# A change to a kernel

A Trainium2 kernel in Tile. Each change is traced through the code before it is run; then its result is given, and at the end why.

## The inputs

From the reference program:

~~~python
D_MODEL = 1024
BATCH = 1
SEQ = 1024
DEPTH = 1
DEC_BATCH = 8
DEC_SEQ = 8
PAST_LEN = 4096
PAGE_SIZE = 128
N_HEADS = 16
N_KV_HEADS = 4
HEAD_DIM = 64
Q_PER_KV = N_HEADS // N_KV_HEADS
ATTN_WIDTH = N_HEADS * HEAD_DIM
KV_WIDTH = N_KV_HEADS * HEAD_DIM
WINDOW = 128
BLOCK = 128
SSM_WIDTH = D_MODEL // 2
SSM_GROUP = 16
SSM_GROUPS = SSM_WIDTH // SSM_GROUP
SSM_STATE = 64
DT_MIN = 1e-3
DT_MAX = 1e-1
D_FF = 2816
IN_WIDTH = ATTN_WIDTH + 2 * KV_WIDTH + SSM_WIDTH + 2 * D_MODEL
SPLIT_POINTS = (
    ATTN_WIDTH,
    ATTN_WIDTH + KV_WIDTH,
    ATTN_WIDTH + 2 * KV_WIDTH,
    ATTN_WIDTH + 2 * KV_WIDTH + SSM_WIDTH,
    ATTN_WIDTH + 2 * KV_WIDTH + SSM_WIDTH + D_MODEL,
)
RMS_EPS = 1e-6
NEG_BIG = -1e30
kernel_name = 'hybrid_swa_sink_s5_macaron_step'
~~~

The reference program's inputs, by name, type and shape:

~~~text
x_prompt: float32 [1, 1024, 1024]
x_sample: float32 [8, 8, 1024]
cache_k_win: float32 [1, 8, 128, 4, 64]
cache_v_win: float32 [1, 8, 128, 4, 64]
state_ssm_re: float32 [1, 8, 32, 64]
state_ssm_im: float32 [1, 8, 32, 64]
ffn_a_norm: float32 [1, 1024]
ffn_a_gate: float32 [1, 1024, 2816]
ffn_a_up: float32 [1, 1024, 2816]
ffn_a_down: float32 [1, 2816, 1024]
mix_norm: float32 [1, 1024]
w_in: float32 [1, 1024, 4096]
attn_sinks: float32 [1, 16]
ssm_lambda_re: float32 [1, 32, 64]
ssm_lambda_im: float32 [1, 32, 64]
ssm_log_dt: float32 [1, 32]
ssm_b_re: float32 [1, 32, 64, 16]
ssm_b_im: float32 [1, 32, 64, 16]
ssm_c_re: float32 [1, 32, 16, 64]
ssm_c_im: float32 [1, 32, 16, 64]
ssm_d: float32 [1, 512]
glu_a: float32 [1, 512, 1024]
glu_b: float32 [1, 512, 1024]
w_out: float32 [1, 1024, 1024]
ffn_b_norm: float32 [1, 1024]
ffn_b_gate: float32 [1, 1024, 2816]
ffn_b_up: float32 [1, 1024, 2816]
ffn_b_down: float32 [1, 2816, 1024]
final_norm: float32 [1024]
~~~

## The kernel

This version passes the check below. Parts that the changes do not touch are left out, as marked.

~~~python
import math
from contextlib import ExitStack
import concourse.bass as bass
import concourse.tile as tile
from concourse import mybir
F32 = mybir.dt.float32
F32R = mybir.dt.float32r
AF = mybir.ActivationFunctionType
OP = mybir.AluOpType
D = 1024
KC = 8
QC = 272
HC = 2 * QC
CH = {0: (0, 384), 1: (384, 384), 2: (768, 320), 10: (0, QC), 11: (QC, QC), 12: (2 * QC, QC), 13: (3 * QC, QC)}
CP, CQ = (0, 1, 2), (10, 11, 12, 13)
NFF = 22
T = 1088
NB = 43
NG = 32
PI2 = 2.0 * math.pi
C14 = round(PI2 * 2 ** 14) / 2 ** 14
MAG = 1.5 * 2 ** 23
M14 = 1.5 * 2 ** 9
EULER = 2.7182817459106445
ECORR = 1.0 - math.log(2.7182817459106445)
PIC = 3.1415925
SINP = (-0.16666666663888147, 0.00833333276964552, -0.00019841086748891826, 2.7536476959619314e-06, -2.408051997348688e-08)
COSP = (-0.4999999999987348, 0.04166666662974876, -0.0013888887143655312, 2.4801285575157165e-05, -2.7533740469382463e-07,
        2.002749730920881e-09)
C_ID, C_SW, C_IO, C_SG, C_NS, C_PM, C_N1 = 0, 128, 256, 384, 385, 386, 388
M_P, M_SC, M_SN, M_SEL, C_N2 = 0, 384, 512, 1024, 1088
NEG = -8e30
def constants():
    import numpy as np
    p = np.arange(128)
    c1 = np.zeros((128, C_N1), np.float32)
    c1[:, C_ID:C_ID + 128] = np.eye(128)
    c1[p, C_SW + (p + 64) % 128] = 1.0
    c1[:, C_IO:C_IO + 128] = np.arange(128)
    c1[:, C_SG] = np.where(p < 64, -1.0, 1.0)
    c1[:, C_NS] = -c1[:, C_SG]
    par = (p // 16) % 2
    c1[:, C_PM] = par == 0
    c1[:, C_PM + 1] = par == 1
    c2 = np.zeros((128, C_N2), np.float32)
    x = np.arange(384)
    c2[:, M_P:M_P + 384] = np.where((x >= p[:, None]) & (x <= p[:, None] + 128), 0.0, NEG)
    t = p % 8
    c2[:, M_SC:M_SC + 128] = np.where(p[None, :] >= t[:, None], 0.0, NEG)
    b, bb, j = np.meshgrid(np.arange(8), np.arange(8), np.arange(8), indexing="ij")
    ok = (b == bb)[None] & (j[None] <= t[:, None, None, None])
    c2[:, M_SN:M_SN + 512] = np.where(ok, 0.0, NEG).reshape(128, 512)
    g, pr, tt = p // 32, (p // 8) % 2, p % 8
    c2[p, M_SEL + g * 16 + pr * 8 + tt] = 1.0
    return c1, c2
class Kern:
    def __init__(s, ctx, tc, a, o):
        s.ctx, s.tc, s.nc, s.a, s.o = ctx, tc, tc.nc, a, o
        E = ctx.enter_context
        s.cst = E(tc.tile_pool(name="cst", bufs=1))
        s.per = E(tc.tile_pool(name="per", bufs=1))
        s.psum = E(tc.tile_pool(name="psum", bufs=1, space=bass.MemoryType.PSUM))
        s.dram = E(tc.tile_pool(name="dram", bufs=1, space=bass.MemoryType.DRAM))
        E(tc.manual_schedule())
        s.hh, s.hl = {}, {}
# ... lines 66 to 71 stand in the diff
    def bank(s, tag, name):
        return s.psum.tile([128, 512], F32, tag=tag, bufs={"d": 3, "a": 2, "b": 2, "m": 1}[tag], name=name)
    def B(s, shape, name, dt=F32R):
        return s.per.tile(shape, dt, tag="B", bufs=NB, name=name)
    def t(s, name, n=408):
        return s.per.tile([128, n], F32, tag="t", bufs=6, name=name)
    def sm(s, shape, name, dt=F32):
        return s.per.tile(shape, dt, tag="s", bufs=5, name=name)
    def small(s, shape, name, bufs=1):
        return s.per.tile(shape, F32, tag="sm_" + name, bufs=bufs, name=name)
    def dr(s, shape, name):
        return s.dram.tile(shape, F32, name=name)
    def split(s, raw, hi, lo, eng=None):
        s.nc.scalar.activation(hi, raw, AF.Copy)
        (eng or s.nc.vector).tensor_sub(lo, raw, hi.bitcast(F32))
    def mm3(s, ps, ops, every=8, more=False):
        n = 3 * len(ops)
        i = 0
        for wh, wl, xh, xl in ops:
            for w, x in ((wh, xh), (wh, xl), (wl, xh)):
                s.nc.tensor.matmul(ps, w, x, start=i == 0 and not more, stop=i == n - 1, skip_group_check=more)
                i += 1
                if i % every == 0 and i < n:
# ... lines 95 to 107 stand in the diff
    def consts(s):
        nc = s.nc
        s.c1 = s.cst.tile([128, C_N1], F32, name="c1")
        nc.scalar.dma_start(s.c1[:, C_ID:C_ID + 128], s.a["c1"][:, C_ID:C_ID + 128])
        one = s.cst.tile([128, 1], F32, name="one")
        nc.vector.memset(one, 0.0)
        nc.scalar.activation(one, one, AF.Silu)
        s.id = s.c1[:, C_ID:C_ID + 128]
        s.sgn = s.c1[:, C_SG:C_SG + 1]
        s.gains = s.cst.tile([128, 4, KC], F32, name="gains")
        s.grow = s.sm([32, 128], "grow")
        for i, n in enumerate(("ffn_a_norm", "mix_norm", "ffn_b_norm", "final_norm")):
            g = s.a[n] if n == "final_norm" else s.a[n][0]
            nc.scalar.dma_start(s.grow[8 * i:8 * i + 8, :], g.rearrange("(k p) -> k p", p=128))
        s.mhalf = s.cst.tile([128, 5], F32, name="mhalf")
        nc.vector.memset(s.mhalf, -0.5)
        s.ones = s.cst.tile([128, 1], F32, name="ones")
        nc.vector.memset(s.ones, 1.0)
    def rstd_of(s, c, ms, ph):
        r = s.small([128, 3], "rstd", 2)
        s.nc.gpsimd.tensor_tensor(r, ms, s.mhalf[:, 0:3], op=OP.pow)
        return r
    def spread(s, c, r, ph):
        ps = s.bank("m", f"rbc{ph}_{c}")
        for i, m in s.tiles_of(c):
            s.nc.tensor.transpose(ps[:, i * 128:i * 128 + m], r[:m, i:i + 1].to_broadcast([m, 128]), s.id[:m, :m])
        return ps
    def h_of(s, c, k, rbc, g, eng=None):
        o, n = CH[c]
        if k not in s.hh:
            s.hh[k], s.hl[k] = s.B([128, T], f"hh{k}"), s.B([128, T], f"hl{k}")
        t = s.t(f"hraw{g}_{c}_{k}")
        s.nc.vector.scalar_tensor_tensor(t[:, :n], s.x[k][:, o:o + n], s.gains[:, g, k:k + 1], rbc[:, :n], op0=OP.mult, op1=OP.mult)
        s.split(t[:, :n], s.hh[k][:, o:o + n], s.hl[k][:, o:o + n], eng or s.nc.gpsimd)
    def hsplit(s, sub, op, raw, eng):
        hi, lo = s.B([128, 4, QC], f"{op}h{sub}"), s.B([128, 4, QC], f"{op}l{sub}")
        s.split(raw, hi, lo, eng)
        s.hop[sub, op] = hi, lo
    def hop_steps(s, sub, R):
        V = s.nc.vector
        t = {}
        def get(k):
            return t[k] if k in t else R[k]
        def sum(n, a, b, into):
            def f():
                x = s.B([128, 4, QC], f"{n}raw{sub}", F32) if into is None else get(into)
                V.tensor_sub(x, get(a), get(b))
                t[n] = x
            return f
        def hi(n, k):
            def f():
                s.hop[sub, n] = s.B([128, 4, QC], f"{n}h{sub}"), s.B([128, 4, QC], f"{n}l{sub}")
                s.nc.scalar.activation(s.hop[sub, n][0], get(k), AF.Copy)
            return f
        def lo(n, k):
            def f():
                V.tensor_sub(s.hop[sub, n][1], get(k), s.hop[sub, n][0].bitcast(F32))
                s.hopl.add((sub, n))
            return f
        return [sum("t1", (1, 0), (0, 0), (0, 0)), sum("t2", (1, 1), "t1", None), hi("t2", "t2"), sum("t3", (1, 1), (1, 0), (1, 0)),
                lo("t2", "t2"), hi("t1", "t1"), sum("t4", (0, 1), "t2", "t2"), lo("t1", "t1"), hi("t3", "t3"), hi("t4", "t4"), lo("t3", "t3"),
                lo("t4", "t4")]
    def need_op(s, sub, op):
        while (sub, op) not in s.hop or op[0] == "t" and (sub, op) not in s.hopl:
            if s.pending:
                s.pop()
            else:
                s.low.pop(0)()
        return s.hop[sub, op]
    def quarters(s, sub):
        return {(e, i): s.B([128, 4, QC], f"raw{e}{i}_{sub}", F32) for e in range(2) for i in range(2)}
    def normed(s, c):
        sub, e = divmod(c - 10, 2)
        o = CH[c][0]
        if e == 0:
            s.R = s.quarters(sub)
        R = s.R
        def raw(k, rbc):
            s.nc.vector.scalar_tensor_tensor(R[e, k // 4][:, k % 4, :], s.x[k][:, o:o + QC], s.gains[:, 2, k:k + 1], rbc[:, :QC], op0=OP.mult, op1=OP.mult)
        s.pending += s.norm_steps(c, "o", 2, raw)
        if sub and e:
            def spill():
                s.x_spill()
                s.x = {}
            s.pending.append(spill)
        s.pending += [lambda: s.hsplit(sub, f"b1{e + 1}", R[e, 0], s.nc.vector), lambda: s.hsplit(sub, f"b2{e + 1}", R[e, 1], s.nc.vector)]
        if e:
            s.low += s.hop_steps(sub, R)
    def start(s, g):
        nc = s.nc
        V, A, TE, P = nc.vector, nc.scalar, nc.tensor, nc.gpsimd
        xt, w, wr = {}, {}, {}
        def load(i):
            m = 128 if i < 8 else 64
            t = s.B([128, D], f"xt{i}", F32)
            src = s.a["x_prompt"][0, i * 128:(i + 1) * 128, :] if i < 8 else s.a["x_sample"].rearrange("b t d -> (b t) d")
            nc.sync.dma_start(t[:m], src)
            xt[i] = t, m
        def wload(j):
            st = {}
            for n in ("gate", "up"):
                s.wtile(s.a[f"ffn_a_{n}"][0, :, j * 128:(j + 1) * 128], f"{n}c{j}", st, n)
                wr[j, n] = st[n]
                w[j, n] = s.B([128, KC, 128], f"{n}c{j}h"), s.B([128, KC, 128], f"{n}c{j}l")
        def whi(j, n, i):
            q = slice(4 * i, 4 * i + 4)
            A.activation(w[j, n][0][:, q], wr[j, n][:, q], AF.Copy)
        def wlo(j, n, i):
            q = slice(4 * i, 4 * i + 4)
            V.tensor_sub(w[j, n][1][:, q], wr[j, n][:, q], w[j, n][0][:, q].bitcast(F32))
        for i in range(3):
            load(i)
        wload(0)
        load(3)
        load(4)
        wload(1)
        for i in range(5, 9):
            load(i)
        nc.sync.dma_start(s.c1[:, C_SW:], s.a["c1"][:, C_SW:])
        X = [s.B([128, 2, HC], f"x0_{q}", F32) for q in range(4)]
        Y = {}
        ssq = [s.small([128, 2, 4], f"sqx{i}") for i in range(3)]
        ms = [s.small([128, 4], f"msx{i}") for i in range(3)]
        grp = {i: (0, i) if i < 3 else (1, i - 3) if i < 5 else (2, i - 5) for i in range(9)}
        for q in range(3):
            V.memset(ssq[q], 0.5)
        def stats(i):
            t, m = xt[i]
            q, n = grp[i]
            j1, j2 = s.sm([128, 512], f"junk{i}"), s.sm([128, 512], f"junka{i}")
            V.scalar_tensor_tensor(j1[:m], t[:m, 0:512], 1.0, t[:m, 0:512], op0=OP.mult, op1=OP.mult, accum_out=ssq[q][:m, 0, n:n + 1])
            A.activation(j2[:m], t[:m, 512:1024], AF.Square, accum_out=ssq[q][:m, 1, n:n + 1])
        def rstd(q):
            V.tensor_add(ms[q], ssq[q][:, 0, :], ssq[q][:, 1, :])
            V.tensor_scalar(ms[q], ms[q], 1.0 / D, 1e-6, op0=OP.mult, op1=OP.add)
            P.tensor_tensor(ms[q], ms[q], s.mhalf[:, 0:4], op=OP.pow)
        def tr(ps, c, i, k):
            t, m = xt[i]
            TE.transpose(ps[:, c:c + m], t[:m, k * 128:(k + 1) * 128], s.id[:m, :m])
        T0 = {(0, 0): 0, (0, 1): 2, (1, 0): 4, (1, 1): 6}
        rb, R, bt = {}, {}, {}
        def bc(sub, e):
            i0 = T0[sub, e]
            ps = s.bank("m", f"rbp{sub}{e}")
            for i in range(i0, min(i0 + 3, 9)):
                q, n = grp[i]
                m = xt[i][1]
                TE.transpose(ps[:, (i - i0) * 128:(i - i0) * 128 + m], ms[q][:m, n:n + 1].to_broadcast([m, 128]), s.id[:m, :m])
            o = sub * HC + e * QC - i0 * 128
            rb[sub, e] = ps[:, o:o + QC]
        def raw(sub, e, k):
            if (sub, e, k // 4) not in R:
                R[sub, e, k // 4] = s.B([128, 4, QC], f"raw{e}{k // 4}_{sub}", F32) if sub == 0 else Y[e, k // 4]
            r = R[sub, e, k // 4]
            x = X[k // 2][:, k % 2, e * QC:(e + 1) * QC] if sub == 0 else r[:, k % 4, :]
            V.scalar_tensor_tensor(r[:, k % 4, :], x, s.gains[:, 0, k:k + 1], rb[sub, e], op0=OP.mult, op1=OP.mult)
        def hilo(sub, e, k, n, lo):
            op = f"b{k // 4 + 1}{e + 1}"
            if (sub, op) not in s.hop:
                s.hop[sub, op] = s.B([128, 4, QC], f"{op}h{sub}"), s.B([128, 4, QC], f"{op}l{sub}")
            h, l = (t[:, k % 4:k % 4 + n, :] for t in s.hop[sub, op])
            r = R[sub, e, k // 4][:, k % 4:k % 4 + n, :]
            if lo:
                V.tensor_sub(l, r, h.bitcast(F32))
            else:
                A.activation(h, r, AF.Copy)
        def spill(sub, q):
            d = s.xd
            if sub == 0:
                nc.sync.dma_start(d[2 * q:2 * q + 2, :, 0:HC].rearrange("k p t -> p k t"), X[q])
            else:
                e, i = divmod(q, 2)
                nc.sync.dma_start(d[4 * i:4 * i + 4, :, HC + e * QC:HC + (e + 1) * QC].rearrange("k p t -> p k t"), Y[e, i])
        def xcopy(k, c0, ps, eng):
            n = ps.shape[1]
            while n:
# ... lines 284 to 327 left out
        def hstep(sub, i):
            if sub not in hs:
                hs[sub] = s.hop_steps(sub, {(e, i): R[sub, e, i] for e in range(2) for i in range(2)})
# ... lines 331 to 334 left out
        def put(p, k, f, *args):
            todo.setdefault((p, k), []).append(lambda: f(*args))
        def puts(where, steps):
            steps = list(steps)
            for p, k, n in where:
                for _ in range(n):
                    put(p, k, *steps.pop(0))
            assert not steps
        def feed(sub, e):
            r, h, l = [(raw, sub, e, k) for k in range(KC)], [(hilo, sub, e, 2 * k, 2, False) for k in range(4)], [(hilo, sub, e, 2 * k, 2, True) for k in range(4)]
            return [r[0], r[1], h[0], r[2], r[3], l[0], h[1], r[4], r[5], l[1], h[2], r[6], r[7], l[2], h[3], l[3]]
        raw(0, 0, 0)
        hilo(0, 0, 0, 1, False)
        wlo(0, "gate", 0)
        hilo(0, 0, 0, 1, True)
        wlo(0, "up", 0)
        raw(0, 0, 1)
        for k in range(1, KC):
            put(0, k - 1, hilo, 0, 0, k, 1, False)
            if k + 1 < KC:
                put(0, k - 1, raw, 0, 0, k + 1)
            put(0, k - 1, hilo, 0, 0, k, 1, True)
        puts([(0, 1, 1), (0, 2, 1), (0, 5, 1), (0, 6, 1), (1, 0, 1), (1, 1, 1)], [(whi, j, n, i) for j, i in ((0, 1), (1, 0), (1, 1)) for n in ("gate", "up")])
        puts([(0, 2, 1), (0, 3, 1), (0, 6, 1), (0, 7, 1), (1, 2, 1), (1, 3, 1)], [(wlo, j, n, i) for j, i in ((0, 1), (1, 0), (1, 1)) for n in ("gate", "up")])
        puts([(0, 2, 1), (0, 3, 1), (0, 4, 1), (0, 5, 1)], [(tr34, h) for h in (3, 0, 1, 2)])
        puts([(0, 6, 1), (0, 7, 1)], [(xc34, k) for k in (6, 7)])
        puts([(0, 7, 1), (1, 0, 1), (1, 1, 1)], [(stats, 3), (stats, 4), (rstd, 1)])
        puts([(1, k, 1) for k in range(6)], [(xc34, k) for k in range(6)])
        put(1, 4, bc, 0, 1)
        puts([(1, 5, 3), (1, 6, 4), (1, 7, 3), (2, 0, 2), (2, 1, 2), (2, 2, 1), (2, 3, 1)], feed(0, 1))
        puts([(2, q, 1) for q in range(4)], [(spill, 0, q) for q in range(4)])
        for k in range(KC):
            put(2, k, tr5, k)
            put(2 + (k + 1) // 8, (k + 1) % 8, xc5, k)
        puts([(2, 5, 2), (3, 1, 2)], [(spill, 1, q) for q in (0, 2, 1, 3)])
        puts([(2, 4, 1), (2, 5, 1), (2, 6, 1), (2, 7, 1), (3, 0, 1)], [(stats, i) for i in range(5, 9)] + [(rstd, 2)])
        puts([(2, 3, 1), (2, 5, 1), (2, 6, 1), (4, 2, 1), (4, 5, 2), (5, 1, 1), (5, 3, 1), (5, 4, 2), (6, 1, 1), (6, 4, 1)], [(hstep, 0, i) for i in range(12)])
        put(3, 2, bc, 1, 0)
        puts([(3, 4, 3), (3, 5, 4), (3, 6, 3), (3, 7, 4), (4, 0, 1), (4, 1, 1)], feed(1, 0))
        put(4, 0, g.load)
        put(4, 1, bc, 1, 1)
        puts([(4, 3, 3), (4, 4, 4), (4, 6, 3), (5, 0, 4), (5, 2, 2)], feed(1, 1))
        puts([(6, 0, 1), (6, 2, 1), (6, 3, 1), (6, 5, 1), (7, 0, 1), (7, 2, 1)], [(hstep, 1, i) for i in range(6)])
        puts([(6, 6, 1), (6, 7, 1), (7, 1, 1), (7, 3, 1), (7, 4, 1), (7, 6, 1), (7, 7, 1)], [(nextp,)] * 7)
        s.pending += [lambda i=i: hstep(1, i) for i in (7, 6, 8, 10, 9, 11)]
        def before(p, k):
            for f in todo.get((p, k), ()):
                f()
        for _ in s.plain("a", w, hid, before):
            pass
        for _ in prep:
            pass
    def sq_add(s, c, m, ph):
        nc = s.nc
        o, n = CH[c]
        if m == 0:
            s.sq[c] = s.t(f"sqsum{ph}_{c}")
            nc.scalar.activation(s.sq[c][:, :n], s.x[m][:, o:o + n], AF.Square)
            return
        t = s.t(f"sqt{ph}_{c}_{m}")
        nc.scalar.activation(t[:, :n], s.x[m][:, o:o + n], AF.Square)
        s.sq_flush()
        s.sqp = c, n, t
    def sq_flush(s):
        if s.sqp:
            c, n, t = s.sqp
            s.nc.vector.tensor_add(s.sq[c][:, :n], s.sq[c][:, :n], t[:, :n])
            s.sqp = None
    def norm_steps(s, c, ph, g, raw=None):
        nc = s.nc
        st = {}
        sq = s.sq[c]
        def one():
            ps = s.bank("m", f"ssp{ph}_{c}")
            for i, m in s.tiles_of(c):
                nc.tensor.matmul(ps[:m, i:i + 1], sq[:, i * 128:i * 128 + m], s.ones, start=True, stop=True)
            ms = s.small([128, 3], "ms", 2)
            for i, m in s.tiles_of(c):
                if m < 128:
                    nc.vector.memset(ms[:, i:i + 1], 1.0)
                nc.vector.tensor_scalar(ms[:m, i:i + 1], ps[:m, i:i + 1], 1.0 / D, 1e-6, op0=OP.mult, op1=OP.add)
            st["r"] = s.rstd_of(c, ms, ph)
        def two():
            st["rbc"] = s.spread(c, st["r"], ph)
        def h(k):
# ... lines 420 to 426 stand in the diff
    def wtile(s, src, name, st, key):
        r = s.B([128, KC, 128], "r" + name, F32)
        s.nc.sync.dma_start(r, src.rearrange("(k p) f -> p k f", p=128))
        st[key] = r
    def wsplit(s, st, key, shape, name, eng=None):
        hi, lo = s.B(shape, name + "h"), s.B(shape, name + "l")
        s.split(st[key], hi, lo, eng)
        st[key] = hi, lo
    def hops(s, w, c, w2=None):
        o, n = CH[c]
        h, l = w
# ... lines 438 to 447 stand in the diff
                        for ps, n in ((pg, "gate"), (pu, "up")):
                            wh, wl = (t[:, k, :] for t in w[j, n])
                            for i, (l, r) in enumerate(((wh, xh), (wl, xh), (wh, xl))):
# ... lines 451 to 457 stand in the diff
                    h = hid[j][:, o:o + QC]
                    s.nc.scalar.activation(h, pg[:, :QC], AF.Silu)
                    s.nc.vector.tensor_mul(h, h, pu[:, :QC])
                    if e:
                        s.nc.gpsimd.dma_start(s.hd[j, :, sub * HC:(sub + 1) * HC], hid[j][:, sub * HC:(sub + 1) * HC])
                    p += 1
            del s.hop[sub, "b12"]
    def plain_unit(s, ph):
        w, wr, hid = {}, {}, {}
        class U:
            long = True
            def load(u):
                s.hop, s.hopl = {}, set()
                u.more(0)
            def more(u, j):
                st = {}
                for n in ("gate", "up"):
                    s.wtile(s.a[f"ffn_{ph}_{n}"][0, :, j * 128:(j + 1) * 128], f"{n}c{ph}{j}", st, n)
                    wr[j, n] = st[n]
            def split(u, j, n, i):
                if not i:
                    w[j, n] = s.B([128, KC, 128], f"{n}c{ph}{j}h"), s.B([128, KC, 128], f"{n}c{ph}{j}l")
                q = slice(4 * i, 4 * i + 4)
                h, l = w[j, n]
                s.split(wr[j, n][:, q], h[:, q], l[:, q])
            def prep(u):
                for i in range(2):
# ... lines 485 to 501 stand in the diff
        steps = []
        for n in range(N):
            steps += [("P1", n)] + ([("D", n - 1)] if n else []) + [(k, n) for k in ("P6", "P5", "P27")]
        steps.append(("D", N - 1))
        made = {"P1": ("a11",), "D": ("a22", "s4"), "P6": ("s2",), "P5": ("s1",), "P27": ("s3", "a12")}
        def load(n):
            if n >= N:
                return
            j = units[n][0][0]
            st_ = {}
            for w in ("gate", "up"):
                s.wtile(s.a[f"ffn_{ph}_{w}"][0, :, j * 128:(j + 1) * 128], f"{w}{ph}{j}_{n}", st_, w)
            raw[n] = st_["gate"], st_["up"]
        def sums(kind, n):
            g, u = raw[n][:2]
            if kind == "P6":
                s1 = s.sm([128, 4, 128], f"s1{ph}{n}")
                V.tensor_add(s1, u[:, 0:4], u[:, 4:8])
                V.tensor_sub(u[:, 0:4], g[:, 0:4], u[:, 0:4])
                V.tensor_sub(g[:, 0:4], s1, g[:, 0:4])
                raw[n] = g, u, s1
            if kind == "D":
                V.tensor_sub(g[:, 4:8], g[:, 4:8], g[:, 0:4])
        def source(name, n):
            g, u = raw[n][:2]
            return {"a11": g[:, 0:4], "s2": g[:, 0:4], "a12": g[:, 4:8], "s4": g[:, 4:8], "s3": u[:, 0:4], "a22": u[:, 4:8],
                    "s1": raw[n][2] if len(raw[n]) > 2 else None}[name]
        def tasks(i):
            out = []
            if 0 <= i < len(steps):
                k2, n2 = steps[i]
                for name in made[k2]:
                    def hi(name=name, n=n2):
                        w = s.B([128, 2, 4, 128], f"{name}{ph}{n}")
                        A.activation(w[:, 0], source(name, n), AF.Copy)
                        ops[n, name] = w
                    def lo(name=name, n=n2):
                        w = ops[n, name]
                        V.tensor_sub(w[:, 1], source(name, n), w[:, 0].bitcast(F32))
                    out += [hi, lo]
            if i + 1 < len(steps):
                kind, n = steps[i + 1]
                if kind in ("P6", "D"):
                    out.append(lambda: sums(kind, n))
            return out
        def prod(ps, n, a, sub, b, more):
            w = ops[n, a]
            bh, bl = s.need_op(sub, b)
            yield from s.mm3(ps[:, :QC], [(w[:, 0, k, :], w[:, 1, k, :], bh[:, k, :], bl[:, k, :]) for k in range(4)], 6, more)
        def half(j, sub):
            if j not in hid:
                hid[j] = s.B([128, T], f"hid{ph}{j}", F32)
            o = sub * HC
            return hid[j][:, o:o + QC], hid[j][:, o + QC:o + HC]
        def p1(n, e):
            j, sub = units[n][e]
            x = s.bank("ab"[n % 2], f"X{ph}{j}_{sub}")
            h1, h2 = half(j, sub)
            st[n, e] = d = {"X": x, "h1": h1, "h2": h2}
            yield from prod(x, n, "a11", sub, "b11", False)
            A.activation(h1, x[:, :QC], AF.Copy)
            yield
        def p6(n, e):
            j, sub = units[n][e]
            d = st[n, e]
            yield from prod(d["X"], n, "s2", sub, "t2", True)
            d["u"] = s.t(f"u{ph}{j}_{sub}")[:, :QC]
            A.activation(d["u"], d["X"][:, :QC], AF.Copy)
            yield
        def p5(n, e):
            j, sub = units[n][e]
            d = st[n, e]
            d["V"] = s.bank("d", f"V{ph}{j}_{sub}")
            yield from prod(d["V"], n, "s1", sub, "t1", False)
            yield
        def p2(n, e):
            j, sub = units[n][e]
            d = st[n, e]
            y = s.bank("d", f"Y{ph}{j}_{sub}")
            yield from prod(y, n, "a12", sub, "b21", False)
# ... lines 582 to 584 left out
        def p7(n, e):
            j, sub = units[n][e]
# ... lines 587 to 591 left out
        def p4(n, e):
            j, sub = units[n][e]
# ... lines 594 to 597 left out
        def p3(n, e):
            j, sub = units[n][e]
# ... lines 600 to 607 left out
        class U:
            long = True
            def load(u):
                load(0)
# ... lines 612 to 616 left out
            def main(u):
                s.hop_live = True
                for i, (kind, n) in enumerate(steps):
                    if kind == "P1":
                        load(n + 1)
                    es = range(len(units[n]))
                    if kind in ("P1", "P6", "P5"):
                        parts = [{"P1": p1, "P6": p6, "P5": p5}[kind](n, e) for e in es]
                    elif kind == "P27":
# ... lines 626 to 631 left out
                    for p in parts:
                        for _ in p:
                            done += 1
                            while fs and len(fs) > (total - done) * 2:
                                fs.pop(0)()
                            if fs:
                                fs.pop(0)()
                            yield None if n < N - 1 else "load" if kind in ("P1", "P6") or i < len(steps) - 3 else "open"
# ... lines 640 to 646 left out
    def d_unit(s, ph, js, last=None):
        nc = s.nc
        stt = {}
        class U:
            st = stt
            def load(u):
# ... lines 653 to 672 left out
            def one(u, m, c):
# ... lines 674 to 681 left out
            def main(u):
                if last is None:
                    order = [(0, 0), (0, 1), (1, 0), (1, 1), (0, 2), (1, 2)] + [(m, c) for m in range(2, KC) for c in range(3)]
                    for i, (m, c) in enumerate(order):
                        yield from u.one(m, c)
# ... lines 687 to 689 left out
                for c in range(3):
                    for m in range(KC):
                        yield from u.one(m, c)
# ... lines 693 to 695 left out
                    s.pending += s.norm_steps(c, *last)
        return U()
    def last_unit(s, ph, js):
# ... lines 699 to 703 left out
        def main():
# ... lines 705 to 716 left out
            for i in range(9):
# ... lines 718 to 721 left out
                two = s.small([128, 2], "ssq2", 2)
                for hf in range(2):
# ... lines 724 to 728 left out
                    A.activation(jk[:m], x[:m, sl], AF.Square, accum_out=two[:m, hf:hf + 1])
                    if hf == 0 and i:
                        out(i - 1)
                    if hf:
                        rstd(i, m, two)
                    yield
            out(8)
        def rstd(i, m, two):
            ms, rs[i] = s.small([128, 1], "msf", 2), s.small([128, 1], "rf", 2)
            V.tensor_add(ms[:m], two[:m, 0:1], two[:m, 1:2])
# ... lines 739 to 750 left out
    def ssm_setup(s):
# ... lines 752 to 758 left out
        def P():
            return prm[:, free.pop(0), :]
# ... lines 761 to 767 left out
        with nc.allow_non_contiguous_dma(reason="one value per channel"):
# ... lines 769 to 990 left out
    def load_u(s):
        s.U = []
        for j in range(4):
# ... lines 994 to 996 left out
            s.U.append(u)
# ... lines 998 to 1028 left out
    def ssm_core(s):
# ... lines 1030 to 1032 left out
        batches, tabs, load = s.batches, s.tabs, s.tab_load
# ... lines 1034 to 1085 left out
        for i in range(len(batches) + 1):
            if i + 2 < len(batches):
                load(i + 2)
# ... lines 1089 to 1091 left out
            while not (fe and be):
# ... lines 1093 to 1126 left out
    def u_unit(s, ms):
        nc = s.nc
        st = {}
        class U:
            def load(u):
# ... lines 1132 to 1163 left out
    def kv_unit(s):
        nc = s.nc
        st = {}
        class U:
            def load(u):
# ... lines 1169 to 1194 left out
    def col_unit(s, col, name, evac, end=None):
        st = {}
        class U:
            def load(u):
# ... lines 1199 to 1335 left out
    def attn_pv(s):
        p = s.pc
        if p:
            while not all(s.tgc.get(f, 0) > p[4] // 3 for f in (2 * p[3], 2 * p[3] + 1)):
# ... lines 1340 to 1489 left out
    def y_load(s):
        s.yr = []
        for k in range(4):
# ... lines 1493 to 1495 left out
            s.yr.append(y)
    def y_split(s):
        s.yh, s.yl = [], []
        for k in range(4):
# ... lines 1500 to 1505 left out
            s.yh.append(hi)
            s.yl.append(lo)
            yield
    def glu_unit(s, m):
        nc = s.nc
        V, A = nc.vector, nc.scalar
        st = {}
        class U:
            def load(u):
                r = s.B([128, 2, 4, 128], f"rglu{m}", F32)
                for i, n in enumerate(("glu_a", "glu_b")):
                    nc.sync.dma_start(r[:, i], s.a[n][0, :, m * 128:(m + 1) * 128].rearrange("(k p) f -> p k f", p=128))
                st[0] = r
                st["ts"], st["m1"] = s.B([128, T], f"tsl{m}", F32), s.B([128, T], f"m1l{m}", F32)
                nc.sync.dma_start(st["ts"], s.tsd[m])
                nc.sync.dma_start(st["m1"], s.m1d[m])
            def prep(u):
                s.wsplit(st, 0, [128, 2, 4, 128], f"wglu{m}")
                g3 = st["m1"][:, D:T].rearrange("p (b t) -> p b t", t=8)
                V.scalar_tensor_tensor(g3, g3, 1.0, s.sat[:, :, m, :], op0=OP.add, op1=OP.mult)
                yield
            def main(u):
                wh, wl = st[0]
                if m % 2 == 0:
                    for i in range(2):
                        s.mh[i, m // 2] = tuple(s.B([128, 2, HC], f"m{p}{i}_{m}") for p in "hl")
                for c in CQ:
                    o, n = CH[c]
                    pb, pa = s.bank("b", f"glb{m}_{c}"), s.bank("a", f"gla{m}_{c}")
                    r = s.t(f"glr{m}_{c}")
                    for i, ps in ((1, pb), (0, pa)):
                        yield from s.mm3(ps[:, :n], [(wh[:, i, k, :], wl[:, i, k, :], s.yh[k][:, o:o + n], s.yl[k][:, o:o + n]) for k in range(4)], 6)
                        if i:
                            A.activation(r[:, :n], ps[:, :n], AF.Tanh, scale=0.5)
                        yield
                    V.scalar_tensor_tensor(r[:, :n], r[:, :n], 1.0, pa[:, :n], op0=OP.add, op1=OP.mult)
                    V.scalar_tensor_tensor(r[:, :n], st["ts"][:, o:o + n], 1.0, r[:, :n], op0=OP.add, op1=OP.mult)
                    V.scalar_tensor_tensor(r[:, :n], r[:, :n], 0.5, st["m1"][:, o:o + n], op0=OP.mult, op1=OP.add)
                    s.split(r[:, :n], *s.merged(m, c))
        return U()
    def merged(s, m, c):
        o = (c - 10) % 2 * QC
        return [t[:, m % 2, o:o + QC] for t in s.mh[(c - 10) // 2, m // 2]]
    def x_reload(s):
        for k in range(KC):
            s.x_load(k)
    def x_load(s, k):
        s.x[k] = s.B([128, T], f"xr{k}", F32)
        s.nc.sync.dma_start(s.x[k], s.xd[k])
    def need_x(s, k):
        for i in range(min(k + 4, KC)):
            if i not in s.x:
                s.x_load(i)
        return s.x[k]
    def x_spill(s):
        for k in range(KC):
            s.nc.sync.dma_start(s.xd[k], s.x[k])
    def wo_unit(s, ms, last=None):
        nc = s.nc
        st = {}
        class U:
            def load(u):
                for m in ms:
                    s.wtile(s.a["w_out"][0, :, m * 128:(m + 1) * 128], f"wo{m}", st, m)
            def prep(u):
                for m in ms:
                    s.wsplit(st, m, [128, KC, 128], f"wo{m}")
                    yield
            def main(u):
                for c in CQ:
                    o, n = CH[c]
                    for m in ms:
                        ps = s.bank("d", f"pso{m}_{c}")
                        wh, wl = st[m]
                        yield from s.mm3(ps[:, :n], [(wh[:, k, :], wl[:, k, :], *s.merged(k, c)) for k in range(KC)])
                        xs = s.x[m][:, o:o + n]
                        nc.vector.scalar_tensor_tensor(xs, ps[:, :n], 0.5, xs, op0=OP.mult, op1=OP.add)
                        s.sq_add(c, m, "o")
                        yield
                    s.sq_flush()
                    if last:
                        last(c)
        return U()
    def tick(s):
# ... lines 1590 to 1600 stand in the diff
            while s.acc >= 1.0:
                s.acc -= 1.0
                if next(s.side, "end") == "end":
                    s.side = None
                    break
    def drain_side(s):
        if s.side is not None:
            for _ in s.side:
                pass
            s.side = None
    def run_units(s, units):
        units = list(units)
        N = len(units)
        loaded = set()
        def load(i):
            if i < N and i not in loaded:
                loaded.add(i)
                units[i].load()
        for i, u in enumerate(units):
            free = not getattr(u, "long", False)
            p = None
            for step, tok in enumerate(u.main()):
                free = free or tok == "open"
                if tok == "load":
                    load(i + 1)
                if free:
                    if p is None:
                        load(i + 1)
                        if not any(getattr(v, "long", False) for v in units[i:i + 2]):
                            load(i + 2)
                        p = units[i + 1].prep() if i + 1 < N else iter(())
                    elif step >= 2:
                        next(p, None)
                s.tick()
            for _ in p:
                pass
            if hasattr(u, "end"):
                u.end()
    def ffn_units(s, ph, last):
        s.hid = {}
        cuts = (0, 2, 5, 8, 11, 14, 17, 19, 22)
        out = [s.g_stage(ph)]
        if ph == "b":
            out.insert(0, s.plain_unit(ph))
        js = [tuple(range(a, b)) for a, b in zip(cuts, cuts[1:])]
        out += [s.d_unit(ph, j) for j in js[:-1]]
        out.append(s.d_unit(ph, js[-1], last) if last else s.last_unit(ph, js[-1]))
        return out
def at(u, before=None, after=None):
    if before:
        main = u.main
        def run():
            before()
            yield from main()
        u.main = run
    if after:
        u.end = after
    return u
def body(ctx, tc, a, o):
    s = Kern(ctx, tc, a, o)
    s.consts()
    s.ud, s.xd, s.kvd = s.dr([512, 8, 136], "ud"), s.dr([KC, 128, T], "xd"), s.dr([T, 512], "kvd")
    s.tsd, s.m1d = s.dr([KC, 128, T], "tsd"), s.dr([KC, 128, T], "m1d")
    s.hd = s.dr([NFF, 128, T], "hd")
    s.hready = 0
    s.x, s.mh = {}, {}
    def makeh(c):
        while s.hready < c + 1:
            s.pop()
    s.makeh = makeh
    def side(gen, rate, lead=0.0):
        def f():
            s.drain_side()
            s.side, s.rate, s.acc = gen(), rate, -lead
            if lead:
                next(s.side)
        return f
    units = s.ffn_units("a", ("f", 1))
    at(units[0], before=side(s.ssm_setup, 0.36, 12.0))
    def mix_begin():
# ... lines 1681 to 1683 left out
    at(units[-1], before=mix_begin)
    def mix_first():
        s.poprate = 2.0
    units += [at(s.u_unit((0, 1)), before=mix_first), s.u_unit((2, 3)), at(s.kv_unit(), before=side(s.ssm_core, 1.1))]
    gs = [s.gs_unit(m) for m in range(KC)]
    units += gs[:3]
# ... lines 1690 to 1696 left out
    units += q[:2]
    for g in range(4):
# ... lines 1699 to 1710 left out
        units += blk
# ... lines 1712 to 1716 left out
    units += glu
    units += [s.wo_unit((m,)) for m in range(5)]
    units.append(s.wo_unit((5, 6, 7), s.normed))
    units += s.ffn_units("b", None)
    s.start(units[0])
    s.run_units(units)
# ... lines 1723 to 1729 left out
def kernel(**inputs):
# ... lines 1731 to 1740 left out
    for i, shape in enumerate(_OUTS):
        outs.append(nc.dram_tensor(f"out_{i}_dram", shape, F32, kind="ExternalOutput").ap())
# ... lines 1743 to 1746 left out
~~~

## The check

Each version is built for the chip and then run in the instruction-level simulator with its race detector on. The run must end, and the outputs must be finite and agree with the reference within bounds. A version can fail by a data race, a semaphore race, a deadlock, NaN or inf, wrong values, a read of memory that it has not written, or a refusal by the build. The simulator fills memory that was never written with NaN and refuses most reads of bytes that still belong to an earlier tile. Tile gives a tile its slot at its first write; tiles of one tag take their slots in the order in which the code first writes them, while other ready work may be reordered; a deadlock over slots is found when the kernel is built. The race detector takes semaphore waits and drains, with what follows from them, as order. Queue order serves between TensorE's matmuls and transposes, except in the row-tile case below; on another engine it does not order a compute instruction's write after an earlier compute instruction's read, whatever the distance. It also counts as data races, when nothing orders them, two engines on one PSUM bank and 32-partition quadrant, reads included; two matmuls from different row tiles of one tiling mode into one bank and quadrant; and two Pool instructions in which different Q7 cores both read or both write the same 16 partitions, the cores being counted from each operand's start partition. A wait on an engine's compute instruction covers its earlier compute instructions. Most reads of SBUF or PSUM bytes last written under another tensor's name are refused, padding included.

## Change 1, to the kernel above

~~~diff
--- before.py
+++ after.py
@@ -66,6 +66,7 @@
         s.pending, s.low, s.nl = [], [], 0.0
         s.sq, s.sqp = {}, None
         s.side = None
+        s.nplain = {"a": 2, "b": 1}
         s.np, s.poprate = 0.0, 1.0
         s.rate = 0.0
         s.acc = 0.0
@@ -95,13 +96,17 @@
                     yield
     def pop(s, n=1):
         for _ in range(n):
-            if s.pending:
-                s.pending.pop(0)()
+            f = s.pending.pop(0) if s.pending else None
+            if f:
+                f()
+            elif s.low:
+                s.nl += 0.5
+                if s.nl >= 1.0:
+                    s.nl -= 1.0
+                    s.low.pop(0)()
     def flush(s):
-        while s.pending:
-            s.pending.pop(0)()
-        while s.low:
-            s.low.pop(0)()
+        while s.pending or s.low:
+            s.pop()
     def tiles_of(s, c):
         n = CH[c][1]
         return [(i, min(128, n - i * 128)) for i in range((n + 127) // 128)]
@@ -420,7 +425,8 @@
             s.h_of(c, k, st["rbc"], g)
             if k == KC - 1:
                 s.hready = c + 1
-        pre = [lambda: None] * 3 + [one] + [lambda: None] * 2 + [two]
+        n1, n2 = (10, 4) if raw else (3, 2)
+        pre = [None] * n1 + [one] + [None] * n2 + [two]
         if raw:
             return pre + [lambda k=k: raw(k, st["rbc"]) for k in range(KC)]
         return pre + [lambda k=k: h(k) for k in range(KC)]
@@ -438,10 +444,11 @@
         return [(h[:, k, :], l[:, k, :], s.hh[k][:, o:o + n], s.hl[k][:, o:o + n]) for k in range(KC)]
     def plain(s, ph, w, hid, before=None):
         TE = s.nc.tensor
+        nj = s.nplain[ph]
         p = 0
         for sub in range(2):
             for e in range(2):
-                for j in range(2):
+                for j in range(nj):
                     pg, pu = (s.bank("ab"[p % 2], f"{x}c{ph}{j}_{sub}{e}") for x in "gu")
                     for k in range(KC):
                         xh, xl = (t[:, k % 4, :] for t in s.need_op(sub, f"b{k // 4 + 1}{e + 1}"))
@@ -451,7 +458,7 @@
                                 TE.matmul(ps[:, :QC], l, r, start=k == 0 and i == 0, stop=k == KC - 1 and i == 2)
                         if before:
                             before(p, k)
-                        yield None if p < 5 else "load" if p < 6 else "open"
+                        yield None if p < 4 * nj - 3 else "load" if p < 4 * nj - 2 else "open"
                     if j not in hid:
                         hid[j] = s.B([128, T], f"hidc{ph}{j}", F32)
                     o = sub * HC + e * QC
@@ -485,17 +492,18 @@
                     for n in ("gate", "up"):
                         u.split(0, n, i)
                         yield
+                if s.nplain[ph] > 1:
+                    u.more(1)
             def main(u):
-                u.more(1)
                 def before(p, k):
-                    if p == 0 and k in (4, 5, 6, 7):
+                    if p == 0 and k > 3 and s.nplain[ph] > 1:
                         u.split(1, ("gate", "up")[k % 2], k // 2 - 2)
                 yield from s.plain(ph, w, hid, before)
         return U()
     def g_stage(s, ph):
         nc = s.nc
         V, A, P = nc.vector, nc.scalar, nc.gpsimd
-        units = [[(j, 0), (j, 1)] for j in range(2, NFF)]
+        units = [[(j, 0), (j, 1)] for j in range(s.nplain[ph], NFF)]
         N = len(units)
         raw, ops, st, hid = {}, {}, {}, {}
         LEAD = 3
@@ -1590,11 +1598,6 @@
         s.np += s.poprate
         while s.np >= 1.0:
             s.np -= 1.0
-            if not s.pending and s.low:
-                s.nl += 0.25
-                if s.nl >= 1.0:
-                    s.nl -= 1.0
-                    s.low.pop(0)()
             s.pop()
         if s.side is not None:
             s.acc += s.rate
~~~

### Trace

**Step 1. Hunks in order.**
- `__init__`: adds `s.nplain = {"a": 2, "b": 1}`, host state only.
- `pop`/`flush`: an entry of `s.pending` may now be `None`. A `None`, or an empty list, advances `s.low` by half a step.
- `norm_steps`: the idle lambdas become `None`. The counts are 10 and 4 with `raw`, 3 and 2 otherwise.
- `plain`: `range(2)` becomes `range(nj)`, and the token thresholds become `4 * nj - 3` and `4 * nj - 2`. It touches banks "a"/"b" and `hid`.
- `plain_unit`: `more(1)` moves to `prep` and is conditional, as is the split of j=1. It touches tag "B".
- `g_stage`: units start at `s.nplain[ph]`.
- `tick`: the old trickle of `s.low`, guarded by `not s.pending`, is removed.

**Step 2. `nplain` and `plain` in phase a.** With nj = 2 the thresholds are 5 and 6, the same numbers as before. `start` fills `w[0, n]` and `w[1, n]`, and `g_stage("a")` runs j = 2..21. Nothing changes in phase a here.

**Step 3. `plain` in phase b.** With nj = 1, p runs 0..3: (sub 0, e 0), (0, 1), (1, 0), (1, 1). Banks alternate a, b, a, b, and each position takes two banks of its tag, which has bufs 2. Tokens: p = 0 gives `None`, p = 1 gives "load", p = 2 and 3 give "open". The "load" triggers `g_stage.load`, which calls `load(0)` for `units[0][0][0]` = 1. `hid[0]` is written over four quarters, and each `hd[0]` half goes out when `e` is 1.

Is row j = 1 still produced? `units = [[(j, 0), (j, 1)] for j in range(s.nplain[ph], NFF)]` covers j = 1..21, so N = 21. Inside `g_stage` the printed uses of n are `n % 2`, `n >= N` and `n < N - 1`, none tied to 20. The store lines of `p3`/`p4` are left out; the same functions served j = 2. No fault shows in the printed lines.

**Step 4. `more(1)`.** In phase b `s.nplain[ph] > 1` is false, so neither `wr[1, n]` nor `w[1, n]` is made. `plain` reads `w[j, n]` with j = 0 only. `prep` still splits j = 0 in both halves, and `split` makes the tiles at i = 0. Closed by `for j in range(nj)`.

**Step 5. `None` entries and their callers.** Calling `None` would raise in Python. The printed poppers of `s.pending` are `pop`, `flush` (now through `pop`), `need_op` (through `s.pop()`), `makeh` (through `s.pop()`) and `tick` (through `s.pop()`). `pop` tests `if f:`. `flush` ends, because two idle pops remove one low entry. The appended lambdas in `normed` and `start` are all callable. For norms without `raw`, `s.low` holds nothing from the printed code, as only `normed` fills it, so a `None` does nothing there, like the old lambda.

**Step 6. `None` with `s.low` full: what do the low steps read?** The old code took a low entry from `tick` only under `if not s.pending and s.low`, and from `need_op` and `flush` only once `s.pending` was empty. So a low step always followed every pending step queued with it. The new `pop` takes one whenever a `None` comes up, with `s.pending` still full. The question is whether any `None` can come up ahead of the writes on which a low step depends.

`normed(c)` runs from `wo_unit((5, 6, 7), s.normed)` after each c of `CQ`.
- c = 10: sub 0, e 0. `s.R = s.quarters(sub)` names four F32 tiles raw00, raw01, raw10, raw11; nothing writes them yet. `s.pending` gains 10 `None`, `one`, 4 `None`, `two`, 8 raws writing `R[0, 0]` and `R[0, 1]`, then two `hsplit`. `s.low` stays empty.
- c = 11: sub 0, e 1. `s.pending` gains 10 `None`, `one`, 4 `None`, `two`, 8 raws writing `R[1, 0]` and `R[1, 1]`, then two `hsplit`. In the same call `if e: s.low += s.hop_steps(sub, R)` appends 12 low steps.

So during the 14 `None` of c = 11 itself, `s.low` is already filled, and all 14 stand ahead of the raws of c = 11.

**Step 7. Running those pops.** Take `s.nl` = 0. Leftovers of c = 10 come first; if any `None` of theirs remain they also reach `s.low`, which is only earlier. First `None` of c = 11: `f` is None, `s.low` is nonempty, `s.nl` = 0.5. Second `None`: `s.nl` = 1.0, so `s.low.pop(0)()` runs. That entry is `sum("t1", (1, 0), (0, 0), (0, 0))`, that is

`V.tensor_sub(x, get(a), get(b))` with x = `R[0, 0]`, a = `R[1, 0]`, b = `R[0, 0]`.

`t` is empty, so `get((1, 0))` returns `R[1, 0]`. Its only writer is `raw` of c = 11 for k = 0..3, queued behind the remaining 8 `None`, `one`, 4 `None` and `two`. The read precedes the first write in program order, and no earlier write under that tile name exists.

Fourth `None`: `sum("t2", (1, 1), "t1", None)` reads `R[1, 1]`, also unwritten. By the 14th `None` seven low steps have gone: t1, t2, hi t2, t3, lo t2, hi t1, t4. All of them rest on these reads.

**Step 8. Can scheduling or rate rescue it?** `poprate` changes only when pops happen, not their order. Could `need_op` or `flush` run the raws first? Both go through `pop` from the front of the same list, so the `None` still come first. Could `s.low` be occupied by other entries that absorb the seven pops? The only printed filler is `normed`, and c = 11 is its first filling call. Tile follows dependencies from program order, so it would place the raw's write after this read, never before it.

The values would be wrong as well: t4 overwrites t2 from such data, and t3 writes into `R[1, 0]`, over which the later raws write again. Those come after the read.

**Step 9. The same at sub 1.** At c = 13 the 12 steps for sub 1 join `s.low`. Those of c = 11 not yet done may be consumed by the 14 `None` of c = 12, which is harmless in order. At c = 13, t1 of sub 1, reached before the raws of c = 13, reads unwritten `R[1, 0]` again. A second occurrence, later.

**Step 10. Remaining place: `tick`.** With the block gone, `s.pop()` on an empty `s.pending` does the trickle at 0.5. That is safe by itself, since all pending writers have then been issued.

**Step 11. Weighing.** The plain/strip changes hold in the printed lines. The fault of Step 7 is certain on every schedule: a VectorE subtraction reads `raw10_0` before any instruction has written it. A tile with no first write has no slot of its own, so the build may object at that point, or the simulator meets NaN or another tile's bytes. A deadlock over slots is a lesser possibility. The forecast is a read of never-written memory.

Verdict before the run: it reads memory that it has not written, or goes out of bounds (chance of passing: 4 in 100).

### Result

The version read memory that it had not written, or went out of bounds.

~~~text
RuntimeError: Attempt to read data for sbuf tensor raw10_0_16435 (id: 1473) accessed memory that's potentially conflicting with
  - m1l7_15286 (line 76, 
~~~

## Trying a fix

Step 7 found it: raw10_0_16435 (id 1473) is `R[1, 0]` of sub 0, read unwritten over bytes of m1l7_15286, to which line 76 belongs; the message is cut there. The steps must join `s.low` only after their raws and `hsplit`s, which also mends Step 9.

~~~diff
--- before.py
+++ after.py
@@ -198,5 +198,5 @@
         s.pending += [lambda: s.hsplit(sub, f"b1{e + 1}", R[e, 0], s.nc.vector), lambda: s.hsplit(sub, f"b2{e + 1}", R[e, 1], s.nc.vector)]
         if e:
-            s.low += s.hop_steps(sub, R)
+            s.pending.append(lambda: s.low.extend(s.hop_steps(sub, R)))
     def start(s, g):
         nc = s.nc
~~~

The appended entry stands behind all raws and `hsplit`s of its sub, so no `None` can reach a step too early; `need_op` empties `s.pending` before its own `s.low.pop(0)()`. The idle entries of c = 12 and 13 still advance sub 0. The main risk is a slot deadlock over the 43 "B" tiles, since t-operands now come before the spill of `s.x`; a rough count stays near 40, with left-out lines uncertain. Chance of passing: 82 in 100.

The patched version passed the check.

The run confirms that the printed order now passes; it does not test the Step 9 occurrence alone, nor a chip, since the patched version was not run on one. The patch cures the fault. The `None` entries of c = 11 and c = 13 no longer advance their own sub's steps, an overlap that was never valid. The change otherwise stays. A guard in `pop` that holds back low entries would be another place. The count near 40 rests partly on left-out lines.

## Why change 1 failed

The deciding rule comes from the code: a low step may run only after the raws that it reads. The refusal comes from the message. In the kernel before the change, `tick` took a low entry only under `not s.pending`, and `need_op` and `flush` only once `s.pending` was empty.

A chip would be harmed, by the code: t1 would be computed from another tile's bytes (not run).

The trace in hindsight. Steps 6 and 7 decided it, and their count of seven low steps over 14 `None` holds. Some side remarks of the trace are false, without effect on the verdict. Step 3's list of the uses of n leaves out `n - 1` and `n + 1`. Step 6 says that `pop` takes a low entry whenever a `None` comes up, but it takes one at every second `None`, as Step 7 counts. Step 7 calls `raw` the only writer of `R[1, 0]`, but t3 also writes it, as Step 8 says. Step 7 also says that no earlier write under that tile name exists, but `start` makes and writes an earlier, separate tile of that name in phase a. The result settles the doubt left in Step 11: the simulator refused the read because its bytes conflict with an earlier tile; no build refusal or slot deadlock came first. Step 9's second occurrence at c = 13 comes from the same line, and the patched version does not have it. Step 3 rested on left-out lines of `p3` and `p4`; the patched version keeps those plain changes and passes.

To carry over. When a change lets a second work queue advance before the first is empty, find the earliest point at which each of its entries can run. Check that every buffer the entry reads has been written by then, and that no step still queued has to read the old contents of a buffer that it overwrites.
